# A change to a kernel

A Trainium2 kernel in raw Bass. Each change is traced through the code before it is run; then its result is given, and at the end why.

## The inputs

From the reference program:

~~~python
D_MODEL = 1024
BATCH = 1
SEQ = 256
DEPTH = 2
HGRN_HEADS = 4
HGRN_DIM = 128
HGRN_WIDTH = HGRN_HEADS * HGRN_DIM
RET_HEADS = 4
RET_DIM = 128
RET_WIDTH = RET_HEADS * RET_DIM
SWA_Q_HEADS = 8
SWA_KV_HEADS = 2
SWA_DIM = 64
SWA_Q_WIDTH = SWA_Q_HEADS * SWA_DIM
SWA_KV_WIDTH = SWA_KV_HEADS * SWA_DIM
WINDOW = 128
SWA_BLOCK = 128
N_BRANCHES = 3
CHUNK = 64
ROPE_THETA = 10000.0
N_MEM = 256
X_HEADS = 4
X_DIM = D_MODEL // X_HEADS
PEER_HEADS = 8
PEER_N_KEYS = 128
PEER_N_EXPERTS = PEER_N_KEYS * PEER_N_KEYS
PEER_TOPK = 16
PEER_QDIM = 256
PEER_HALF = PEER_QDIM // 2
PEER_TOK_BLOCK = 128
EPS = 1e-6
NEG_BIG = -1e30
TINY = 1e-30
IN_SIZES = (HGRN_WIDTH,) * 4 + (RET_WIDTH,) * 4 + (SWA_Q_WIDTH, SWA_KV_WIDTH, SWA_KV_WIDTH, N_BRANCHES * D_MODEL)
IN_COLS = int(sum(IN_SIZES))
IN_SPLITS = tuple(int(c) for c in np.cumsum(IN_SIZES)[:-1])
kernel_name = 'hybrid_hgrn2_retnet_swa_peer'
_drawn_inputs = setup_inputs
def setup_inputs(seed: int = 0) -> dict:
    key = jax.random.key(seed)
    ks = jax.random.split(key, 24)
    f32 = jnp.float32
    nrm = lambda k, shape, scale: jax.random.normal(k, shape, f32) * scale
    gain = lambda k, shape: 1.0 + 0.02 * jax.random.normal(k, shape, f32)
    offset = jax.random.randint(ks[2], (BATCH, 1), 0, 4096, dtype=jnp.int32)
    positions = offset + jnp.arange(SEQ, dtype=jnp.int32)[None, :]
    return {
        'x': nrm(ks[0], (BATCH, SEQ, D_MODEL), 1.0),
        'mem': nrm(ks[1], (BATCH, N_MEM, D_MODEL), 1.0),
        'positions': positions,
        'ln_mix': gain(ks[3], (DEPTH, D_MODEL)),
        'w_in': nrm(ks[4], (DEPTH, D_MODEL, IN_COLS), D_MODEL ** -0.5),
        'lb_param': nrm(ks[5], (DEPTH, HGRN_WIDTH), 1.0),
        'hgrn_norm': gain(ks[6], (DEPTH, HGRN_WIDTH)),
        'swa_sinks': nrm(ks[7], (DEPTH, SWA_Q_HEADS), 0.5),
        'w_br_hgrn': nrm(ks[8], (DEPTH, HGRN_WIDTH, D_MODEL), HGRN_WIDTH ** -0.5),
        'w_br_ret': nrm(ks[9], (DEPTH, RET_WIDTH, D_MODEL), RET_WIDTH ** -0.5),
        'w_br_swa': nrm(ks[10], (DEPTH, SWA_Q_WIDTH, D_MODEL), SWA_Q_WIDTH ** -0.5),
        'w_out': nrm(ks[11], (DEPTH, D_MODEL, D_MODEL), D_MODEL ** -0.5),
        'ln_xq': gain(ks[12], (DEPTH, D_MODEL)),
        'ln_xkv': gain(ks[13], (DEPTH, D_MODEL)),
        'w_xq': nrm(ks[14], (DEPTH, D_MODEL, D_MODEL), D_MODEL ** -0.5),
        'w_xk': nrm(ks[15], (DEPTH, D_MODEL, D_MODEL), D_MODEL ** -0.5),
        'w_xv': nrm(ks[16], (DEPTH, D_MODEL, D_MODEL), D_MODEL ** -0.5),
        'w_xo': nrm(ks[17], (DEPTH, D_MODEL, D_MODEL), D_MODEL ** -0.5),
        'ln_ffn': gain(ks[18], (DEPTH, D_MODEL)),
        'peer_wq': nrm(ks[19], (DEPTH, D_MODEL, PEER_HEADS * PEER_QDIM), D_MODEL ** -0.5),
        'peer_keys': nrm(ks[20], (DEPTH, 2, PEER_HEADS, PEER_N_KEYS, PEER_HALF), PEER_HALF ** -0.5),
        'peer_u': nrm(ks[21], (DEPTH, PEER_N_EXPERTS, D_MODEL), D_MODEL ** -0.5),
        'peer_v': nrm(ks[22], (DEPTH, PEER_N_EXPERTS, D_MODEL), PEER_HEADS ** -0.5),
        'ln_final': gain(ks[23], (D_MODEL,)),
    }
def setup_inputs(seed=0):
    import zlib
    import numpy as np
    out = dict(_drawn_inputs(seed))
    spreads = {}
    factors = {'swa_sinks': 4.165, 'ln_xq': 3.651, 'ln_xkv': 3.042, 'ln_final': 2.904}
    for name, (base, spread) in spreads.items():
        noise = np.random.default_rng([zlib.crc32(name.encode()), seed]).standard_normal(out[name].shape)
        drawn = base * np.exp(spread * noise) if base else spread * noise
        out[name] = jnp.asarray(drawn.astype(out[name].dtype))
    for name, factor in factors.items():
        out[name] = (out[name] * factor).astype(out[name].dtype)
    return out
~~~

## The kernel

This version passes the check below. Parts that the changes do not touch are left out, as marked.

~~~python
from contextlib import ExitStack
import numpy as np
import concourse.bass as bass
from concourse import mybir
ALU = mybir.AluOpType
ACT = mybir.ActivationFunctionType
AX = mybir.AxisListType
F32 = mybir.dt.float32
F32R = mybir.dt.float32r
BF16 = mybir.dt.bfloat16
I32 = mybir.dt.int32
U32 = mybir.dt.uint32
P = 128
D = 1024
KC = D // P
T = 256
NT = T // P
DEPTH = 2
# ... lines 19 to 21 left out
HEADS = 4
SWA_DIM = 64
# ... lines 24 to 27 left out
NK = 128
SLOTS = 4
AHEAD = 96
BATCH = 4
# ... lines 32 to 42 left out
G_RQ, G_RK, G_RV, G_RG, G_SQ, G_SKV, G_HF, G_HQ, G_HI, G_HG = range(10)
# ... lines 44 to 53 left out
GROUPS = G_TAIL + N_TAIL
T_RQ, T_RV, T_RG, T_SQ, T_SKV, T_HF, T_HQ, T_HI, T_HG, T_GATE = 0, 8, 10, 14, 18, 20, 24, 28, 30, 34
# ... lines 56 to 59 left out
SQUARES = KC + KC + KC // 2
GATES_OF = (0, KC, 2 * KC)
HALF, QUARTER = 64, 32
RET_HALF = P // 2
LEVELS = (0, 1, 2, 4, 8, 16, 32, 64, 128)
def lay_constants():
# ... lines 66 to 71 left out
    def rotation(dim):
        r = np.zeros((P, P), f)
        for p in range(P):
            half = (p % dim) < dim // 2
# ... lines 76 to 101 left out
def build(nc, a):
    ctx = ExitStack()
    with ctx:
# ... lines 105 to 107 left out
        def sem(name):
            if name not in sems:
                sems[name] = ctx.enter_context(nc.semaphore(name))
            return sems[name]
        x = sb("x", [P, KC, T])
        ring = sb("ring", [P, SLOTS, D])
        w_hi = sb("w_hi", [P, SLOTS, D], F32R)
        w_lo = sb("w_lo", [P, SLOTS, D], F32R)
        h_r = sb("h_r", [P, 2, KC, T], F32R)
        with nc.sbuf_tensor("o_r", [P, 6144], F32R) as o_r:
# ... lines 118 to 120 left out
        ident = sb("ident", [P, P])
        iota = sb("iota", [P, P], BF16)
        iota_f = sb("iota_f", [P, P])
        ones = sb("ones", [P, P])
# ... lines 125 to 131 left out
        low = sb("low", [P, HEADS])
        oml = sb("oml", [P, HEADS])
        eps_pair = sb("eps", [P, 2])
        eps, spare = eps_pair[:, 0:1], eps_pair[:, 1:2]
        rinv = sb("rinv", [P, T])
# ... lines 137 to 144 left out
        def part(at, *shape, dt=F32, of=arena):
            n = int(np.prod(shape)) // (2 if dt is BF16 else 1)
            v = of[:, at:at + n]
            if of is arena and dt is not F32:
                v = v.bitcast(dt)
            if len(shape) == 1:
                return v
            names = "abcd"[:len(shape)]
            return v.rearrange(f"p ({' '.join(names)}) -> p {' '.join(names)}",
                               **{k: n for k, n in zip(names, shape)})
# ... lines 155 to 194 left out
        square = part(14592, KC, T)
# ... lines 196 to 224 left out
        y_rows = part(0, NT, D)
# ... lines 226 to 233 left out
        u_r = [part(0, KC, T, of=o_r), part(2048, KC, T, of=o_r)]
        v_r = [part(6144, KC, T, of=arena_r), part(8192, KC, T, of=arena_r)]
        hr = [h_r[:, 0], h_r[:, 1]]
        gated_r = [part(0, 2, T, of=o_r), part(512, 2, T, of=o_r)]
        bank = ctx.enter_context(nc.psum_tensor("banks", [P, 8, 512], F32))
# ... lines 239 to 259 left out
        def tile_out(n):
            return bank[:, 4 + n % 2, 0:T]
# ... lines 262 to 265 left out
            return bank[:, 2 + i % 2, 0:4 * n].rearrange("p (j b m) -> p j b m", j=HEADS * NT, m=LEVELS[i])
        def level_rows(i):
            n = max(2 * LEVELS[i], QUARTER)
# ... lines 269 to 274 stand in the diff
            return pview(6 - 4 * parity, 2, "p (t u b) -> p t u b", t=BATCH, u=2)
        def batches_of(q):
            n = BATCHES // MIXED
# ... lines 278 to 282 left out
        def loaded(eng, g, s):
            eng.wait_ge(sem(f"slot{s}_loaded"), (g + 1) * 16)
        def used(eng, g, s):
            eng.wait_ge(sem(f"slot{s}_used"), g + 2)
        block = ctx.enter_context(nc.Block())
        @block.sync
        def _(sp):
            sp.dma_start(lbp, a["lb"]).then_inc(sem("lb_loaded"), 16)
            sp.dma_start(smalls[:, :, :], a["small"]).then_inc(sem("small_loaded"), 16)
            def load(g, s):
                sp.dma_start(ring[:, s, :], a["stream"][bass.ds(g * SLOTS + s, 1)].rearrange("a p n -> (a p) n")
                             ).then_inc(sem(f"slot{s}_loaded"), 16)
# ... lines 295 to 298 left out
            for dst, src in ((freq[:, :], a["c_freq"]), (ident[:, :], a["c_ident"]), (iota_f[:, :], a["c_iota"])):
                sp.dma_start(dst, src).then_inc(sem("consts"), 16)
            load(0, 2)
            load(0, 3)
            def refill(g, s):
                sp.wait_ge(sem(f"low{s}"), g)
                load(g, s)
            for l in range(DEPTH):
                def gate_tile(j, parity):
                    sp.wait_ge(sem("multiplied"), l * NK + j * GB - GB)
                    sp.dma_start(gate_tiles[:, parity], a["gates"][:, :, bass.ds(j * GB, GB), :].rearrange("c p b t -> p c b t")
                                 ).then_inc(sem(f"gate{parity}_loaded"), 16)
# ... lines 311 to 315 left out
                for parity in range(2):
                    sp.wait_ge(sem(f"gates_kept{parity}"), l * 128 + 144)
# ... lines 318 to 348 left out
            for t, half, made, at in ((0, 0, "final", 1), (0, 1, "final", 2), (1, 0, "final_act", 1), (1, 1, "final", 3)):
                sp.wait_ge(sem(made), at)
# ... lines 351 to 354 left out
        N_CONST = 3 * 16
        @block.gpsimd
        def _(pool):
            def low_part(g, s):
                pool.wait_ge(sem(f"high{s}"), g + 1)
# ... lines 360 to 365 stand in the diff
                            low_part(l * GROUPS + g, s)
        @block.tensor
        def _(pe):
# ... lines 369 to 372 left out
            for s in range(SLOTS):
                pe.sem_inc(sem(f"slot{s}_used"), 1)
            def rms_sums(src, chunks, ready, at, out):
                pe.wait_ge(ready, at)
# ... lines 377 to 393 stand in the diff
                pe.matmul(bank[:, 6, 0:T], ones[:, :], square[:, 0, :], start=True, stop=True).then_inc(sem("summed"), 1)
            for l in range(DEPTH):
                def ev(name, n=1, per=1):
                    pe.wait_ge(sem(name), l * per + n)
                def settle():
                    pe.sem_inc(sem("pe_settled"), 1)
                def wait_tile(g, s):
                    pe.wait_ge(sem(f"low{s}"), l * GROUPS + g + 1)
                def bank_free(n):
                    pe.wait_ge(sem("bank_free"), l * TILES + n + 1)
                def all_free(n):
                    pe.wait_ge(sem("bank_free"), l * TILES + n + 2)
                def product3(out, lhs, rhs, first, last):
                    pe.matmul(out, lhs[0], rhs[0], start=first, stop=False)
                    pe.matmul(out, lhs[0], rhs[1], start=False, stop=False)
# ... lines 409 to 415 stand in the diff
                        if norm is not None:
                            ev("p_ready", norm * SLOTS + k // 2 + 1, 3 * SLOTS)
                        if parts:
# ... lines 419 to 425 stand in the diff
                        if pairs and k % 2 == 0:
                            ev(pairs, k // 2 + 1, KC // 2)
                        hi, lo = weights(s, k)
                        pe.matmul(wide_out(s), hi, src[:, :, k, :], start=(k == 0), stop=False)
                        m = pe.matmul(tile_out(s), lo, src[:, 0, k, :], start=False, stop=(k == KC - 1))
                    return m
                def wide_tile(g, s, n, src, pairs=None):
                    wait_tile(g, s)
                    bank_free(n)
                    wide_chunks(s, src, range(KC), pairs).then_inc(sem(f"slot{s}_used"), 1)
                def token_group(g, n, src):
                    for s in range(SLOTS):
                        wait_tile(g, s)
                        for t in range(NT):
# ... lines 440 to 445 left out
                            if t:
                                m.then_inc(sem(f"slot{s}_used"), 1)
                            elif s == SLOTS - 1:
                                m.then_inc(sem("token_half"), 1)
                def group(g, n, tile, src):
                    for s in range(SLOTS):
                        tile(g, s, n + s, src)
                def groups(g0, count, n0, tile, src):
# ... lines 454 to 465 stand in the diff
                group(G_RG, T_RG, feature_tile, hr)
                ev("ret_roped")
                for pair in range(HEADS // 2):
# ... lines 469 to 479 left out
                for s in range(2, SLOTS):
                    wait_tile(G_SKV, s)
                    pe.sem_inc(sem(f"slot{s}_used"), 1)
# ... lines 483 to 486 left out
                def weighted(values, scores, out0):
                    for hd in range(HEADS):
                        o = pview(out0, 2, "p (h t) -> p h t", h=HEADS)[:, hd, :]
                        v = values[:, :, hd * P:(hd + 1) * P]
                        first, across, second = scores(hd)
# ... lines 492 to 542 left out
                if l == 0:
                    rms_sums(square, KC, sem("mem_squared"), 1, bank[:, 6, 0:T]).then_inc(sem("mem_summed"), 1)
# ... lines 545 to 601 left out
                def branch_group(b):
# ... lines 603 to 605 left out
                    for s in range(SLOTS):
# ... lines 607 to 612 left out
                        m.then_inc(sem(f"slot{s}_used"), 1)
# ... lines 614 to 623 left out
                for s, chunks in ((0, range(KC - 2)), (1, range(KC - 2)), (0, range(KC - 2, KC)), (1, range(KC - 2, KC))):
# ... lines 625 to 628 left out
                    if KC - 1 in chunks:
                        m.then_inc(sem(f"slot{s}_used"), 1)
# ... lines 631 to 672 left out
                def key_scores(i, r):
                    pe.wait_ge(sem("bank_free"), l * TILES + T_WQ + (i * 2 + r + 1) * SLOTS + 2)
# ... lines 675 to 684 left out
                for i in range(2):
                    for r in range(2):
                        for k in range(SLOTS):
                            first = (i, r) == (0, 0)
                            feature_tile(G_WQ + i * 2 + r, k, T_WQ + (i * 2 + r) * SLOTS + k, v_r if first else hr,
                                         norm=2 if (i, r, k) == (0, 1, 0) else None, parts="v_ready" if first and k == 0 else None)
# ... lines 691 to 697 left out
                def up(g, s, b, parity):
                    wait_tile(g, s)
                    pe.wait_ge(sem("up_free"), l * NK + b + 1)
                    for k in range(KC):
                        m = product3(tile_out(parity), weights(s, k), [v[:, k, :] for v in hr], k == 0, k == KC - 1)
                    m.then_inc(sem(f"slot{s}_used"), 1)
                def up_wide(g, s, b, parity):
                    wait_tile(g, s)
                    pe.wait_ge(sem("up_free"), l * NK + b + 1)
# ... lines 707 to 710 left out
                    m.then_inc(sem(f"slot{s}_used"), 1)
# ... lines 712 to 743 left out
                ev("spread_free", BATCHES + 2, BATCHES)
                if l + 1 == DEPTH:
                    for t in range(NT):
# ... lines 747 to 760 stand in the diff
                    pe.wait_ge(sem("gated"), l * NK + n + 1)
                    down_part(s, parity, 0, first).then_inc(sem("down_half"), 1)
                    down_part(s, parity, 1, first).then_inc(sem(f"slot{s}_used"), 1)
                def main(i, first):
                    for r in range(2):
                        up_wide(G_MAIN + i, 2 * r, AHEAD + i * 2 + r, r)
                        down(G_MAIN + i, 2 * r + 1, i * 2 + r, r, first and r == 0)
                settle()
                main(0, l + 1 < DEPTH)
                with pe.Fori(1, N_MAIN) as i:
                    main(i, False)
                settle()
                with pe.Fori(0, N_TAIL - 1) as i:
                    for s in range(SLOTS):
# ... lines 775 to 797 stand in the diff
                loaded(act, g, s)
                act.activation(w_hi[:, s, :], ring[:, s, :], ACT.Copy).then_inc(sem(f"high{s}"), 1)
            act.sem_inc(sem("bank_free"), 2)
# ... lines 801 to 804 left out
            for parity in range(2):
                act.sem_inc(sem(f"gates_kept{parity}"), 16)
# ... lines 807 to 809 left out
            def squares(b):
                act.activation(square[:, 2 * b:2 * b + 2, :], x[:, 2 * b:2 * b + 2, :], ACT.Square
                               ).then_inc(sem("squared"), 1)
            def unscaled_high(b, gain):
                for k in (2 * b, 2 * b + 1):
                    act.activation(u_r[0][:, k, :], x[:, k, :], ACT.Copy, scale=gain[:, k:k + 1]).then_inc(sem("u_high"), 1)
            high_part(0, 0)
            act.wait_ge(sem("small_loaded"), 16)
# ... lines 818 to 827 stand in the diff
                act.activation(rinv[:, :], bank[:, b, 0:T], ACT.Sqrt, bias=eps[:, :], scale=1.0 / D
                               ).then_inc(sem("rooted"), 1)
            for l in range(DEPTH):
                def ev(name, n=1, per=1):
                    act.wait_ge(sem(name), l * per + n)
                def copied(n):
                    act.wait_ge(sem("bank_free"), l * TILES + n + 2)
                def split_next(g, s):
                    used(act, l * GROUPS + g, s)
                    high_part(l * GROUPS + g + 1, s)
                def parts(src, dst, made, at, per, done):
                    ev(made, at, per)
                    act.activation(dst, src, ACT.Copy).then_inc(sem(done), 1)
                def pair_high(n, b):
                    parts(pair_of(b), hr[0][:, 2 * b:2 * b + 2, :], "p_made", n * SLOTS + b + 1, 3 * SLOTS, "p_high")
# ... lines 843 to 848 stand in the diff
                    if t < SLOTS:
                        pair_high(0, t)
                    if t == SLOTS:
                        for dst, src in ((decay, a["c_decay"]), (level_mask, a["c_level"]), (window, a["c_window"])):
                            act.dma_start(dst, src).then_inc(sem("tables"), 16)
                        act.dma_start(mem, a["mem"]).then_inc(sem("mem_loaded"), 16)
                def evac(g, s, dst):
                    used(act, l * GROUPS + g, s)
                    act.activation(dst, tile_out(s).rearrange("p (a t) -> p a t", a=dst.shape[1]), ACT.Copy
                                   ).then_inc(sem("bank_free"), 1)
                    high_part(l * GROUPS + g + 1, s)
                def evac_low(g, s, dst):
                    used(act, l * GROUPS + g, s)
                    act.activation(dst, wide_out(s)[:, 1:2, :], ACT.Copy).then_inc(sem("low_out"), 1)
# ... lines 863 to 874 left out
                def token_half(t, g, n, dst):
# ... lines 876 to 879 left out
                    act.activation(dst(t), bank[:, 4 + t, :], ACT.Copy).then_inc(sem("bank_free"), 1)
# ... lines 881 to 929 left out
                if l == 0:
                    act.wait_ge(sem("mem_loaded"), 16)
                    act.activation(square, mem, ACT.Square).then_inc(sem("mem_squared"), 1)
# ... lines 933 to 1012 left out
                def square_of(k, n):
                    act.wait_ge(sem("bank_free"), l * TILES + n + k + 3)
                    act.activation(square[:, k, :] if k else fold, x[:, k, :], ACT.Square).then_inc(sem("squared"), 1)
# ... lines 1016 to 1060 left out
                for i in range(2):
                    for s in range(SLOTS):
                        split_next(G_XO + i, s)
                        k = i * SLOTS + s
                        act.wait_ge(sem("bank_free"), l * TILES + T_XO + k + 3)
# ... lines 1066 to 1088 left out
                def gelu(g, s, parity, slot):
                    used(act, l * GROUPS + g, s)
                    act.activation(actv[:, slot, :] if isinstance(slot, int) else
                                   actv[:, bass.ds(slot, 1), :].rearrange("p a t -> p (a t)"),
                                   tile_out(parity), ACT.Gelu).then_inc(sem("up_free"), 1)
# ... lines 1094 to 1134 left out
                def gated_high(m, parity):
                    act.wait_ge(sem("multiplied"), l * NK + m + 1)
# ... lines 1137 to 1142 left out
                def gelu_whole(n, r):
                    act.wait_ge(sem("up_whole"), l * (NK - AHEAD) + n + 1)
                    act.activation(actv[:, TURN + n, :] if isinstance(n, int) else
                                   actv[:, bass.ds(TURN + n, 1), :].rearrange("p a t -> p (a t)"),
                                   tile_out(r), ACT.Gelu).then_inc(sem("up_free"), 1)
# ... lines 1148 to 1159 left out
                def tail(i, last):
                    for s in range(SLOTS):
                        if not (last and s == SLOTS - 1):
                            gated_high(NK - AHEAD + i * SLOTS + s + 1, (s + 1) % 2)
                        if not last:
                            split_next(G_TAIL + i, s)
                with act.Fori(0, N_TAIL - 1) as i:
                    tail(i, False)
                tail(N_TAIL - 1, True)
# ... lines 1169 to 1175 stand in the diff
                if l + 1 == DEPTH:
                    ev("down_half", NK, NK)
                    act.activation(square[:, 0:4, :].rearrange("p k t -> p (k t)"), row_sum(0), ACT.Square,
                                   accum_out=rsum[:, 0:1]).then_inc(sem("row_squared"), 1)
# ... lines 1180 to 1186 stand in the diff
                    act.activation(rsum[:, 3:4], rsum[:, 1:2], ACT.Identity, bias=eps[:, :], scale=1.0 / D
                                   ).then_inc(sem("row_squared"), 1)
                    for s in range(SLOTS):
                        used(act, l * GROUPS + GROUPS - 1, s)
                    act.activation(square[:, 6:8, :].rearrange("p k t -> p (k t)"), bank[:, 3, :], ACT.Square,
                                   accum_out=rsum[:, 2:3]).then_inc(sem("row_squared"), 1)
                    act.wait_ge(sem("row_squared"), 4)
                    act.activation(mx[:, 1:2], rsum[:, 2:3], ACT.Sqrt, bias=rsum[:, 3:4], scale=1.0 / D
                                   ).then_inc(sem("row_rooted"), 1)
                    act.wait_ge(sem("row_scale"), 1)
                    act.wait_ge(sem("row_gained"), 1)
# ... lines 1198 to 1207 stand in the diff
                for b in range(KC // 2):
                    ev("x_added", b + 1, 4)
                    if l + 1 < DEPTH:
                        unscaled_high(b, small)
                    if b:
                        squares(b - 1)
                squares(KC // 2 - 1)
        @block.vector
        def _(dve):
# ... lines 1217 to 1223 left out
            dve.memset(ones[:, :], 1.0).then_inc(sem("setup_dve"), 1)
# ... lines 1225 to 1244 left out
            def low_whole(g, s):
                dve.wait_ge(sem(f"high{s}"), g + 1)
                dve.tensor_tensor(w_lo[:, s, :], ring[:, s, :], w_hi[:, s, :], ALU.subtract).then_inc(sem(f"low{s}"), 1)
            def unscaled_low(k, gain, at):
                dve.wait_ge(sem("u_high"), at + k + 1)
                dve.scalar_tensor_tensor(u_r[1][:, k, :], x[:, k, :], gain[:, k:k + 1], u_r[0][:, k, :],
                                         ALU.mult, ALU.subtract).then_inc(sem("u_ready"), 1)
# ... lines 1252 to 1255 left out
                dve.wait_ge(sem(f"x{k // 2 * 2}_loaded"), 16)
                unscaled_low(k, smalls[:, 0, 0:KC], 0)
            low_whole(0, 1)
# ... lines 1259 to 1267 stand in the diff
            def invert(n):
                dve.wait_ge(sem("rooted"), n + 1)
                dve.reciprocal(rinv[:, :], rinv[:, :]).then_inc(sem("inverted"), 1)
                dve.wait_ge(sem("inverted"), n + 1)
            chained = [0]
            for l in range(DEPTH):
# ... lines 1274 to 1277 left out
                def ev(name, n=1, per=1):
                    dve.wait_ge(sem(name), l * per + n)
                def settle():
                    dve.sem_inc(sem("settled"), 1)
                def out_of_banks(n):
                    dve.wait_ge(sem("bank_free"), l * TILES + n + 2)
                def low_of(dst, src, hi, high, at, per, done):
                    ev(high, at, per)
                    dve.tensor_tensor(dst, src, hi, ALU.subtract).then_inc(sem(done), 1)
# ... lines 1287 to 1295 left out
                def angle(n, dst, quarter):
                    link(dve.tensor_scalar(turn, ang, 1 / two_pi, quarter, ALU.mult, ALU.add))
                    link(dve.tensor_scalar(turn, turn, magic, None, ALU.add))
                    link(dve.tensor_scalar(turn, turn, magic, None, ALU.subtract))
                    link(dve.scalar_tensor_tensor(red, turn, -c1, ang, ALU.mult, ALU.add))
                    link(dve.scalar_tensor_tensor(red, turn, -c2, red, ALU.mult, ALU.add))
                    link(dve.scalar_tensor_tensor(red, turn, -c3, red, ALU.mult, ALU.add))
# ... lines 1303 to 1313 stand in the diff
                        ins = dve.scalar_tensor_tensor(pair_of(b)[:, c, :], x[:, k, :], gain[:, k:k + 1], rinv_p,
                                                       ALU.mult, ALU.mult)
                    ins.then_inc(sem("p_made"), 1)
# ... lines 1317 to 1327 stand in the diff
                pair_low(0, 0)
                scaled_pair(2, gain["mix"])
                first_evac(3)
                pair_low(0, 1)
                scaled_pair(3, gain["mix"])
                first_evac(4)
                pair_low(0, 2)
                ev("rope_tables", 32, 32)
                link(dve.tensor_copy(posf, posi))
# ... lines 1337 to 1424 left out
                def halves(v, m):
# ... lines 1426 to 1493 left out
                def gate_branch(b, tiles=range(SLOTS)):
                    g0 = GATES_OF[b]
                    ev("gates_ready", b + 1, 3)
                    for s in tiles:
# ... lines 1498 to 1501 left out
                        if b == 0:
                            dve.tensor_tensor(o, y, g, ALU.mult).then_inc(sem("bank_free"), 1)
                        else:
                            dve.tensor_tensor(g, y, g, ALU.mult).then_inc(sem("bank_free"), 1)
# ... lines 1506 to 1518 left out
                summed = pview(6, 2, "p (h t) -> p h t", h=HEADS)
# ... lines 1520 to 1533 left out
                    dve.wait_ge(sem("squared"), l * SQUARES + KC // 2 + n * KC + k + 1)
# ... lines 1535 to 1543 left out
                    dve.tensor_tensor(o, o, tile_out(k), ALU.add).then_inc(sem("bank_free"), 1)
# ... lines 1545 to 1557 left out
                    dve.tensor_tensor(dst[:, k, :], tile_out(k), dst[:, k, :], ALU.add).then_inc(sem("bank_free"), 1)
# ... lines 1559 to 1676 left out
                def one_hots(i, j, parity):
# ... lines 1678 to 1681 left out
                    for t in range(BATCH):
                        at = bass.ds(i * P + j * BATCH + t, 1)
# ... lines 1684 to 1689 left out
                def spread_out(i, j, parity):
                    dve.wait_ge(sem("table_high"), l * BATCHES + i * (BATCHES // MIXED) + j + 1)
                    table = table_out(parity).rearrange("p t u b -> p u b t")
                    at = j % per_chunk * BATCH
                    chunk = stage[:, j // per_chunk % 2, :, at:at + BATCH]
                    dve.tensor_tensor(chunk, chunk, table[:, 1], ALU.add).then_inc(sem("spread_free"), 1)
                def low_part(g, s):
                    dve.wait_ge(sem(f"high{s}"), l * GROUPS + g + 1)
                    dve.tensor_tensor(w_lo[:, s, :], ring[:, s, :], w_hi[:, s, :], ALU.subtract
                                      ).then_inc(sem(f"low{s}"), 1)
                settle()
                for i in range(MIXED):
                    dve.wait_ge(sem("sel_turned_out"), l * NT + i + 1)
                    at = bass.ds(i * P, P)
# ... lines 1704 to 1706 left out
                    dve.tensor_copy(w_first, w_head_r[:, at]).then_inc(sem("weights_split"), 1)
# ... lines 1708 to 1715 left out
                def multiply(m, slot, parity, b):
                    a3 = actv[:, slot, :] if isinstance(slot, int) else \
                        actv[:, bass.ds(slot, 1), :].rearrange("p a t -> p (a t)")
                    if not (isinstance(m, int) and m == 0):
                        dve.wait_ge(sem("gated"), l * NK + m)
# ... lines 1721 to 1723 left out
                def gated_low(m, parity):
                    dve.wait_ge(sem("gated_high"), l * NK + m + 1)
                    dve.tensor_tensor(gated_r[1][:, parity, :], product, gated_r[0][:, parity, :],
                                      ALU.subtract).then_inc(sem("gated"), 1)
# ... lines 1728 to 1730 left out
                dve.wait_ge(sem("up_free"), l * NK + AHEAD + 2)
# ... lines 1732 to 1734 left out
                def add_up(n, r):
                    dve.wait_ge(sem("up_low"), l * (NK - AHEAD) + n + 1)
                    dve.tensor_tensor(tile_out(r), tile_out(r), low_half[:, r, :], ALU.add).then_inc(sem("up_whole"), 1)
# ... lines 1738 to 1753 left out
                def tail(i, last):
                    for r in range(16):
                        s, g = r % 4, G_TAIL + i * 4 + r // 4
                        n = NK - AHEAD + i * 16 + r
                        if not (last and r == 15):
                            used(dve, l * GROUPS + g - (s == 0), (s - 1) % 4)
                            dve.wait_ge(sem("up_free"), l * NK + n + 4)
# ... lines 1761 to 1771 left out
                if l + 1 == DEPTH:
# ... lines 1773 to 1782 left out
                    dve.tensor_tensor(square[:, 0:2, :].rearrange("p k t -> p (k t)"), bank[:, 2, :], gfin[:, 0:512], ALU.mult
                                      ).then_inc(sem("row_gained"), 1)
                    dve.wait_ge(sem("row_rooted"), 2)
                    dve.reciprocal(mx[:, 1:2], mx[:, 1:2]).then_inc(sem("row_scale"), 1)
                    dve.wait_ge(sem("row_scale"), 1)
# ... lines 1788 to 1802 stand in the diff
                    if b + 1 < KC // 2:
                        add_y(b + 1)
# ... lines 1805 to 1814 stand in the diff
    from concourse.bass_utils import run_bass_kernel_spmd
    f = np.float32
# ... lines 1817 to 1819 left out
    def tiles(w):
# ... lines 1821 to 1826 left out
    pair = np.concatenate([np.r_[j * SWA_DIM:(j + 1) * SWA_DIM, (j + 4) * SWA_DIM:(j + 5) * SWA_DIM] for j in range(4)])
    halves = np.concatenate([np.r_[h * P + s * RET_HALF:h * P + (s + 1) * RET_HALF]
# ... lines 1829 to 1837 left out
        for g, part in ((G_RQ, rq[:, halves]), (G_RK, rk[:, halves]), (G_RG, rg), (G_SQ, sq[:, pair]), (G_HF, hf), (G_HQ, hq),
                        (G_HG, hg), (G_GATE, gl[:, :late]), (G_LATE, gl[:, late:]), (G_XK, w_xk[l]), (G_OUT, w_out[l]),
                        (G_XQ, w_xq[l]), (G_XO, w_xo[l]), (G_WQ, peer_wq[l])):
            put(g, tiles(np.asarray(part)))
        for g, part in ((G_RV, rv), (G_HI, hi), (G_XV, w_xv[l])):
            put(g, token_tiles(np.asarray(part)))
        for s, part in enumerate((sv, sk, sk, sk)):
            put(G_SKV, tiles(part), s)
        for b, part in enumerate((w_br_ret[l], np.asarray(w_br_swa[l])[pair], w_br_hgrn[l])):
# ... lines 1847 to 1879 left out
~~~

## The check

Each version is built for the chip and then run in the instruction-level simulator with its race detector on. The run must end, and the outputs must be finite and agree with the reference within bounds. A version can fail by a data race, a semaphore race, a deadlock, NaN or inf, wrong values, a read of memory that it has not written, or a refusal by the build. The simulator fills memory that was never written with NaN and refuses most reads of bytes that still belong to an earlier tile.

## Change 1, to the kernel above

~~~diff
--- before.py
+++ after.py
@@ -269,6 +269,10 @@
             return [slice(p0, p0 + n) for p0 in range(0, P, n)]
         def row_sum(t):
             return bank[:, 2 * t:2 * t + 2, :].rearrange("p b n -> p (b n)")
+        def second_out(n):
+            return bank[:, 4 + n % 2, T:2 * T]
+        def turned(b):
+            return bank[:, (6, 7, 0, 1)[b], :]
         def wide_out(n):
             return bank[:, 4 + n % 2, :].rearrange("p (u t) -> p u t", u=2)
         def table_out(parity):
@@ -360,6 +364,8 @@
                 pool.tensor_tensor(w_lo[:, s, :], ring[:, s, :], w_hi[:, s, :], ALU.subtract
                                    ).then_inc(sem(f"low{s}"), 1)
             for l in range(DEPTH):
+                if l:
+                    low_part(l * GROUPS, 2)
                 for g0, g1 in ((1, G_GATE), (G_GATE + 1, G_MAIN)):
                     with pool.Fori(g0, g1) as g:
                         for s in range(SLOTS):
@@ -377,17 +383,10 @@
                 for k in range(chunks):
                     m = pe.matmul(out, ones[:, :], src[:, k, :], start=(k == 0), stop=(k == chunks - 1))
                 return m
-            def rms_pairs(at, b=6):
-                for k in range(KC):
-                    if k % 2 == 0:
-                        pe.wait_ge(sem("squared"), at + k // 2 + 1)
-                    m = pe.matmul(bank[:, b, 0:T], ones[:, :], square[:, k, :], start=(k == 0), stop=(k == KC - 1))
-                m.then_inc(sem("summed"), 1)
             def folded_pairs(l):
-                for b, ready, at in ((0, "folded", 2 * l), (KC // 2 - 1, "squared", l * SQUARES + KC // 2)):
-                    pe.wait_ge(sem(ready), at)
-                    for k in (2 * b, 2 * b + 1):
-                        m = pe.matmul(bank[:, 0, 0:T], ones[:, :], square[:, k, :], start=(k == 0), stop=(k == KC - 1))
+                pe.wait_ge(sem("folded"), (l + 1) * (KC // 2 - 1))
+                for k in range(2):
+                    m = pe.matmul(bank[:, 0, 0:T], ones[:, :], square[:, k, :], start=(k == 0), stop=(k == 1))
                 m.then_inc(sem("summed"), 1)
             def folded_sum(n):
                 pe.wait_ge(sem("tiles_folded"), n + 1)
@@ -409,7 +408,7 @@
                     return pe.matmul(out, lhs[1], rhs[0], start=False, stop=last)
                 def weights(s, k):
                     return [w[:, s, k * P:(k + 1) * P] for w in (w_hi, w_lo)]
-                def feature_tile(g, s, n, src, norm=None, pairs=None, parts=None):
+                def feature_tile(g, s, n, src, norm=None, pairs=None, parts=None, out=None):
                     wait_tile(g, s)
                     bank_free(n)
                     for k in range(KC):
@@ -419,7 +418,8 @@
                             ev(parts, k + 1, KC)
                         if pairs and k % 2 == 0:
                             ev(pairs, k // 2 + 1, KC // 2)
-                        m = product3(tile_out(s), weights(s, k), [v[:, k, :] for v in src], k == 0, k == KC - 1)
+                        m = product3(tile_out(s) if out is None else out, weights(s, k), [v[:, k, :] for v in src],
+                                     k == 0, k == KC - 1)
                     m.then_inc(sem(f"slot{s}_used"), 1)
                 def wide_chunks(s, src, chunks, pairs):
                     for k in chunks:
@@ -454,12 +454,37 @@
                     settle()
                     with pe.Fori(0, count) as i:
                         group(g0 + i, n0 + i * SLOTS, tile, src)
+                def first_tiles(tiles):
+                    for t in tiles:
+                        pe.wait_ge(sem(f"{'low' if l else 'high'}{t}"), l * GROUPS + 1)
+                        bank_free(T_RQ + t)
+                    for b in range(KC // 2):
+                        pair = [(t, k) for t in tiles for k in (2 * b, 2 * b + 1)]
+                        pe.wait_ge(sem("u_high"), l * KC + 2 * b + 2)
+                        for t, k in pair:
+                            pe.matmul(tile_out(t), weights(t, k)[0], u_r[0][:, k, :], start=(k == 0), stop=False)
+                        if b == 0:
+                            for t in tiles:
+                                wait_tile(G_RQ, t)
+                        for t, k in pair:
+                            pe.matmul(tile_out(t), weights(t, k)[1], u_r[0][:, k, :], start=False, stop=False)
+                        pe.wait_ge(sem("u_ready"), l * KC + 2 * b + 2)
+                        for t, k in pair:
+                            m = pe.matmul(tile_out(t), weights(t, k)[0], u_r[1][:, k, :], start=False, stop=(k == KC - 1))
+                            if k == KC - 1:
+                                m.then_inc(sem(f"slot{t}_used"), 1)
                 settle()
-                for t in range(2 * SLOTS):
-                    feature_tile(G_RQ + t // SLOTS, t % SLOTS, T_RQ + t, u_r, parts=None if t else "u_ready")
-                    if t == 0:
-                        folded_pairs(l) if l else rms_pairs(0, 0)
-                        pe.wait_ge(sem("consts"), N_CONST)
+                if l:
+                    first_tiles((0, 1))
+                else:
+                    first_tiles((0,))
+                    feature_tile(G_RQ, 1, T_RQ + 1, u_r)
+                folded_pairs(l)
+                pe.wait_ge(sem("consts"), N_CONST)
+                for s in (2, 3):
+                    feature_tile(G_RQ, s, T_RQ + 1, u_r, out=second_out(s))
+                for s in range(SLOTS):
+                    feature_tile(G_RQ + 1, s, T_RQ + SLOTS + s, u_r)
                 ev("p_ready", SLOTS, 3 * SLOTS)
                 ev("rope_tables", 32, 32)
                 token_group(G_RV, T_RV, hr)
@@ -747,14 +772,12 @@
                         for k in range(KC):
                             pe.matmul(bank[:, 2 * t + k // 4, k % 4 * P:(k % 4 + 1) * P], x[:, k, t * P:(t + 1) * P],
                                       ident[:, :], is_transpose=True, start=(k % 4 == 0), stop=True, skip_group_check=True)
-                def down_part(s, parity, t, first=False, by_half=False):
-                    parts = [(u, v, half) for u, v in ((0, 0), (1, 0), (0, 1)) for half in range(2)]
-                    for u, v, half in sorted(parts, key=lambda p: p[2]) if by_half else parts:
-                        m = pe.matmul(bank[:, 2 * t + half, :], gated_r[v][:, parity, t * P:(t + 1) * P],
-                                      (w_hi, w_lo)[u][:, s, half * 512:(half + 1) * 512],
-                                      start=(first and (u, v) == (0, 0)), stop=True, skip_group_check=True)
-                        if by_half and half == 0 and v:
-                            m.then_inc(sem("first_columns"), 1)
+                def down_part(s, parity, t, first=False, halves=(0, 1)):
+                    for u, v in ((0, 0), (1, 0), (0, 1)):
+                        for half in halves:
+                            m = pe.matmul(bank[:, 2 * t + half, :], gated_r[v][:, parity, t * P:(t + 1) * P],
+                                          (w_hi, w_lo)[u][:, s, half * 512:(half + 1) * 512],
+                                          start=(first and (u, v) == (0, 0)), stop=True, skip_group_check=True)
                     return m
                 def down(g, s, n, parity, first=False):
                     wait_tile(g, s)
@@ -775,23 +798,27 @@
                         down(G_TAIL + i, s, NK - AHEAD + i * SLOTS + s, s % 2)
                 for s in range(2):
                     down(GROUPS - 1, s, NK - SLOTS + s, s % 2)
-                for s in range(2, SLOTS):
-                    wait_tile(GROUPS - 1, s)
-                    ev("gated", NK - SLOTS + s + 1, NK)
-                    down_part(s, s % 2, 0).then_inc(sem("down_half"), 1)
-                for s in range(2, SLOTS):
-                    last = l + 1 == DEPTH and s == SLOTS - 1
-                    down_part(s, s % 2, 1, by_half=last).then_inc(sem(f"slot{s}_used"), 1)
+                wait_tile(GROUPS - 1, 2)
+                ev("gated", NK - 1, NK)
+                down_part(2, 0, 0).then_inc(sem("down_half"), 1)
+                down_part(2, 0, 1, halves=(0,))
+                wait_tile(GROUPS - 1, 3)
+                ev("gated", NK, NK)
+                down_part(3, 1, 0).then_inc(sem("down_half"), 1)
+                down_part(2, 0, 1, halves=(1,)).then_inc(sem("slot2_used"), 1)
+                down_part(3, 1, 1, halves=(0,)).then_inc(sem("first_columns"), 1)
+                down_part(3, 1, 1, halves=(1,)).then_inc(sem("slot3_used"), 1)
                 if l + 1 < DEPTH:
                     pe.wait_ge(sem("up_free"), l * NK + NK + 2)
-                    for t in range(NT):
-                        for k in range(KC):
-                            if k % 4 == 0:
-                                ev(f"y_out{t}{k // 4}")
-                            m = pe.transpose(bank[:, 4 + k // 2, (k % 2) * T + t * P:(k % 2) * T + (t + 1) * P],
-                                             y_rows[:, t, k * P:(k + 1) * P], ident[:, :])
-                            if t and k % 2:
-                                m.then_inc(sem("y_turned"), 1)
+                    for b in range(KC // 2):
+                        for t in range(NT):
+                            if b % 2 == 0:
+                                ev(f"y_out{t}{b // 2}")
+                            for c in range(2):
+                                k = 2 * b + c
+                                m = pe.transpose(turned(b)[:, c * T + t * P:c * T + (t + 1) * P],
+                                                 y_rows[:, t, k * P:(k + 1) * P], ident[:, :])
+                        m.then_inc(sem("y_turned"), 1)
         @block.scalar
         def _(act):
             def high_part(g, s):
@@ -818,10 +845,9 @@
             for b in range(KC // 2):
                 act.wait_ge(sem(f"x{2 * b}_loaded"), 16)
                 unscaled_high(b, smalls[:, 0, 0:KC])
-                if b:
-                    squares(b - 1)
             high_part(0, 1)
-            squares(KC // 2 - 1)
+            for b in range(KC // 2):
+                squares(b)
             high_part(0, 2)
             def take_root(n, b=6):
                 act.wait_ge(sem("summed"), n + 1)
@@ -843,6 +869,8 @@
                 for dst, src in ((posi, a["pos"].partition_broadcast(P).rearrange("p a t -> p (a t)")), (rot, a["c_rot"])):
                     act.dma_start(dst, src).then_inc(sem("rope_tables"), 16)
                 split_next(-1, 3)
+                if l:
+                    act.activation(spare[:, :], eps[:, :], ACT.Sqrt)
                 take_root(l * 3, 0)
                 for t in range(2 * SLOTS):
                     split_next(G_RQ + t // SLOTS, t % SLOTS)
@@ -1169,7 +1197,8 @@
                 if l + 1 < DEPTH:
                     split_next(GROUPS - 1, 0)
                     split_next(GROUPS - 1, 1)
-                act.activation(spare[:, :], eps[:, :], ACT.Sqrt)
+                if l + 1 == DEPTH:
+                    act.activation(spare[:, :], eps[:, :], ACT.Sqrt)
                 def y_out(t, half):
                     act.activation(y_rows[:, t, half * 512:(half + 1) * 512], bank[:, 2 * t + half, :], ACT.Copy
                                    ).then_inc(sem(f"y_out{t}{half}"), 1)
@@ -1180,7 +1209,7 @@
                     act.wait_ge(sem("row_squared"), 1)
                     act.activation(mx[:, 0:1], rsum[:, 0:1], ACT.Sqrt, bias=eps[:, :], scale=1.0 / D
                                    ).then_inc(sem("row_rooted"), 1)
-                    act.wait_ge(sem("first_columns"), 1)
+                    ev("first_columns")
                     act.activation(square[:, 4:6, :].rearrange("p k t -> p (k t)"), bank[:, 2, :], ACT.Square,
                                    accum_out=rsum[:, 1:2]).then_inc(sem("row_squared"), 1)
                     act.wait_ge(sem("row_squared"), 2)
@@ -1198,10 +1227,10 @@
                     act.activation(y_rows[:, 1, 0:512], square[:, 0:2, :].rearrange("p k t -> p (k t)"), ACT.Copy,
                                    scale=mx[:, 1:2]).then_inc(sem("final_act"), 1)
                     continue
-                split_next(GROUPS - 1, 2)
                 ev("down_half", NK, NK)
                 y_out(0, 0)
                 y_out(0, 1)
+                split_next(GROUPS - 1, 2)
                 for s in range(SLOTS):
                     used(act, l * GROUPS + GROUPS - 1, s)
                 y_out(1, 1)
@@ -1259,9 +1288,11 @@
             def fold_pair(l, b):
                 dve.wait_ge(sem("squared"), l * SQUARES + b + 1)
                 if b > 1:
-                    dve.wait_ge(sem("folded"), 2 * l - 1)
+                    dve.wait_ge(sem("folded"), l * (KC // 2 - 1) + b - 1)
                 o = square[:, 0:2, :]
                 dve.tensor_tensor(o, o, square[:, 2 * b:2 * b + 2, :], ALU.add).then_inc(sem("folded"), 1)
+            for b in range(1, KC // 2):
+                fold_pair(0, b)
             low_whole(0, 2)
             dve.wait_ge(sem("consts"), N_CONST)
             link(dve.tensor_copy(iota[:, :], iota_f[:, :]))
@@ -1303,11 +1334,13 @@
                     link(dve.tensor_scalar(red_p, red, quarter * two_pi, pi, ALU.add, ALU.min))
                     dve.tensor_scalar(dst[:, n, :], red_p, -pi, None, ALU.max).then_inc(sem("angles"), 1)
                     ev("angles", 2 * n + (1 if quarter == 0 else 2), 4)
-                def scaled_evac(g, s, dst):
+                def scaled_evac(g, s, dst, src=None):
                     used(dve, l * GROUPS + g, s)
-                    dve.tensor_tensor(dst, tile_out(s), rinv[:, :], ALU.mult).then_inc(sem("bank_free"), 1)
+                    dve.tensor_tensor(dst, tile_out(s) if src is None else src, rinv[:, :], ALU.mult
+                                      ).then_inc(sem("bank_free"), 1)
                 def first_evac(t):
-                    scaled_evac(G_RQ + t // SLOTS, t % SLOTS, part(0, 2 * HEADS, T)[:, t, :])
+                    scaled_evac(G_RQ + t // SLOTS, t % SLOTS, part(0, 2 * HEADS, T)[:, t, :],
+                                second_out(t) if t in (2, 3) else None)
                 def scaled_pair(b, gain):
                     for c in range(2):
                         k = 2 * b + c
@@ -1317,11 +1350,11 @@
                 def pair_low(n, b):
                     low_of(hr[1][:, 2 * b:2 * b + 2, :], pair_of(b), hr[0][:, 2 * b:2 * b + 2, :], "p_high",
                            n * SLOTS + b + 1, 3 * SLOTS, "p_ready")
+                low_whole(l * GROUPS, 3)
                 invert(l * 3)
                 first_evac(0)
                 link(dve.tensor_copy(rinv_p, rinv[:, :]))
                 scaled_pair(0, gain["mix"])
-                low_whole(l * GROUPS, 3)
                 first_evac(1)
                 scaled_pair(1, gain["mix"])
                 first_evac(2)
@@ -1788,15 +1821,14 @@
                     scaled_row(1, 1)
                     continue
                 link(dve.tensor_copy(small[:, :], smalls[:, l + 1, :]))
-                for s in range(SLOTS - 1):
+                for s in range(2):
                     low_whole(l * GROUPS + GROUPS, s)
-                for s in range(SLOTS):
-                    used(dve, l * GROUPS + GROUPS - 1, s)
+                ev("first_columns")
                 dve.tensor_copy(y_rows[:, 1, 0:512], bank[:, 2, :]).then_inc(sem("y_out10"), 1)
                 def add_y(b):
                     ev("y_turned", b + 1, 4)
                     o = x[:, 2 * b:2 * b + 2, :]
-                    dve.tensor_tensor(o, o, bank[:, 4 + b, :].rearrange("p (c t) -> p c t", c=2), ALU.add
+                    dve.tensor_tensor(o, o, turned(b).rearrange("p (c t) -> p c t", c=2), ALU.add
                                       ).then_inc(sem("x_added"), 1)
                 add_y(0)
                 for b in range(KC // 2):
@@ -1805,10 +1837,9 @@
                     for k in (2 * b, 2 * b + 1):
                         if l + 1 < DEPTH:
                             unscaled_low(k, small, l * KC + KC)
-                    if b == KC // 2 - 2 and l + 1 < DEPTH:
-                        fold_pair(l + 1, 1)
                 if l + 1 < DEPTH:
-                    fold_pair(l + 1, 2)
+                    for b in range(1, KC // 2):
+                        fold_pair(l + 1, b)
 def kernel(x, mem, positions, ln_mix, w_in, lb_param, hgrn_norm, swa_sinks, w_br_hgrn, w_br_ret, w_br_swa, w_out,
            ln_xq, ln_xkv, w_xq, w_xk, w_xv, w_xo, ln_ffn, peer_wq, peer_keys, peer_u, peer_v, ln_final):
     import concourse.bacc as bacc
~~~

### Trace

1. Hunks in order.
- New views: `second_out(n)` is bank 4+n%2, columns 256:512; `turned(b)` is banks 6, 7, 0, 1.
- Pool: for l=1, `low_part(GROUPS, 2)` (waits `high2`, increments `low2`).
- PE: `rms_pairs` removed; `folded_pairs` waits `folded` ≥ 3(l+1) and sums two chunks into bank 0.
- `feature_tile` gains `out`; `first_tiles` interleaves tiles; tiles 2 and 3 write `second_out` under `bank_free(T_RQ+1)`.
- `down_part` takes `halves`; the tail is reordered; `first_columns` is now incremented in both layers.
- Transposes go b-outer into `turned(b)`.
- ACT: squares moved; the spare Sqrt moved; `ev("first_columns")`; `split_next(GROUPS-1, 2)` moved.
- DVE: three folds per layer; `low_whole(l*GROUPS, 3)` earlier; evacs 2, 3 read `second_out`; the tail waits `first_columns` in place of four `used`; `add_y` reads `turned(b)`.

2. `folded`. DVE makes three increments per layer. Layer 0: b=2 waits 1, b=3 waits 2, PE waits 3. Layer 1: b=2 waits 4, b=3 waits 5, PE waits 6. `squared` waits are l·20+b+1: 2, 3, 4 and 22, 23, 24; ACT gives 1..4 at the start, and the old layer-1 wait was 20+4=24, in agreement. All eight chunks end in `square[:, 0:2]`, so the sum is unchanged.

3. `low2` and `first_tiles`. DVE's tail now covers slots 0, 1; Pool's added call waits `high2` ≥ GROUPS+1, given by ACT's moved `split_next(GROUPS-1, 2)`, which waits `slot2_used` before rewriting `w_hi[:, 2]`. The count of `low2` stays one per group. For l=0 the hi matmuls follow `high0` ≥ 1, the lo ones `wait_tile`. `u_high` is waited at l·8+2b+2 (2..8, then 10..16), the same for `u_ready`; `unscaled_low` waits `u_high` at+k+1 with at=8, consistent. Tiles 0 and 1 are in banks 4 and 5, each with `start=(k == 0)` on its first matmul, so the interleaved groups do not share a zero region.

4. Tiles 2 and 3 against the evacs of tiles 0 and 1. `bank_free` starts at 2 (`act.sem_inc(sem("bank_free"), 2)`); `bank_free(n)` waits l·TILES+n+1. With l=0:
- evac of tile t makes the count t+3.
- Old: tile 2 waited 3 (evac 0 done), tile 3 waited 4 (evac 1 done).
- New: tiles 2 and 3 both wait `bank_free(T_RQ + 1)` = 2, met at the start.
Evac 0 is `used(dve, 0, 0)` then `tensor_tensor(dst, tile_out(0), rinv)`, reading bank 4 columns 0:256, after `invert(0)`. Tile 2 writes bank 4 columns 256:512 on all 128 partitions. Does anything order the two? PE before tile 2: `folded_pairs` (waits `folded`), `consts`, `wait_tile(G_RQ, 2)` (`low2` ≥ 1, from DVE's `low_whole(0, 2)`, which precedes evac 0), `bank_free` 2. DVE before evac 0: `low_whole(0, 3)`, `rooted` (after `summed`, issued before tile 2), `slot0_used`. None of these waits on `slot2_used`, and PE waits for no increment of evac 0. The PE write and the DVE read of bank 4 are unordered, on disjoint bytes.

5. Is that a fault? The Trainium skill, page "PSUM — Partial Sum Buffer", states that two engines touching the same bank and quadrant at once collide even on disjoint columns, and that guards must be by bank, not by address. Timing: `summed` fires just before tile 2 starts; ACT then runs `split_next(-1, 3)`, the root; DVE the reciprocal, then evac 0. Tiles 2 and 3 hold 24 matmuls each, in banks 4 and 5. Evac 0 can fall within tile 2, and evac 1 (bank 5 columns 0:256, after `scaled_pair(0)`) is likewise unordered with tile 3's writes to bank 5 columns 256:512. The `start=True` of tile 2 clears only bits, and tile 0's group is finished, so the data of tile 0 survives.

6. Tiles 4 onward. `feature_tile(G_RQ+1, s, 4+s)` waits 5+s. Tile 4 (bank 4, 0:256) waits 5 = evac 2 done, which follows evac 0 on DVE; tile 5 waits 6 = evac 3; tile 7 waits 8 = evac 5. These close on `bank_free`.

7. PE tail, l=0. Order: slot 2 banks 0, 1 (`down_half`), slot 2 bank 2, slot 3 banks 0, 1 (`down_half`), slot 2 bank 3 (`slot2_used`), slot 3 bank 2 (`first_columns`), slot 3 bank 3 (`slot3_used`). The same page says matmuls complete in program order, so `slot2_used` covers all reads of slot 2, and `first_columns` follows the last write of bank 2. DVE's copy of bank 2 runs beside writes to bank 3, a different bank. `down_half` still totals NK. ACT's `ev("first_columns")` has per=1, n=1, so l=1 waits 2; DVE at l=0 waits 1. Each wait is met by one increment.

8. Removed `used(dve, …)` waits. They covered the copy of bank 2, now under `first_columns`; DVE's later work follows `y_turned`, which comes after all down matmuls on PE.

9. Transposes. b=0 waits `y_out00`, `y_out10` and writes bank 6; b=1 bank 7; b=2 waits `y_out01`, `y_out11` and writes bank 0; b=3 bank 1. ACT's reads of banks 0 and 1 end with `y_out00` and `y_out01`, both waited by then. Chunks k=0..3 lie in columns 0:512 of `y_rows`, k=4..7 in 512:1024, matching the waits. `y_turned` gives 1..4, and `add_y(b)` waits b+1, reading one bank while PE writes the next. Banks 6, 7 were also written before (4+k//2 reached 7).

10. Layer 1 start. `first_tiles((0, 1))` writes banks 4, 5 while `add_y` reads 7, 0, 1: no overlap, and `up_free` was waited before the transposes. `folded_pairs(1)` writes bank 0 after `folded` 6, which follows all `add_y` via `squared` 24 and `x_added`. In layer 1 step 4 repeats: tiles 2, 3 wait TILES+2, met before evac 0.

11. Deadlock check. ACT at the start: four `unscaled_high`, `high_part(0, 1)`, squares, `high_part(0, 2)`; DVE: lows, folds, `low_whole(0, 2)`; then `low_whole(0, 3)` needs `high3`, given by `split_next(-1, 3)` before `take_root`. For l=1 that needs `slot3_used` of layer 0's tail, already given. No cycle. The spare Sqrt reads `eps`, writes `spare`, in different layers from the other spare write; its ordering against earlier writes of `spare` lies in lines left out.

12. Weighing. Counts, values and liveness close. One thing stays open: tiles 2 and 3 write the upper columns of banks 4 and 5 with no semaphore against DVE's reads of the lower columns by evacs 0 and 1. The bytes are disjoint, so a byte-only detector would let it through, and the Trainium skill does not say how the simulator treats it; the hardware rule makes it a bank conflict, met first in layer 0 just after `summed`. The forecast is a PSUM bank conflict reported as a data race.

Verdict before the run: it fails with a data race (chance of passing: 36 in 100).

### Result

The version failed with a data race.

~~~text
PsumBankConflict: PSUM bank conflict (core 0): DVE READ(banks) and the earlier PE WRITE(banks) both use PSUM bank 4, partitions 0-31, and nothing orders them: the earlier instruction is PE instruction #98 and engine DVE is only synchronized with PE instructions through #74.
Prior Instruction I-1042 :  PE Matmult out=[dt.float32@banks_set+2304:[[4096, 128], [1, 256]]] in=[dt.float32r@o_r_set+1792:[[6144, 128], [1, 256]], dt.float32r@w_lo_set+2944:[[4096, 128], [1, 128]]] start_tensor_calc=False stop_tensor_calc=True tile_size=(128, 128) tile_position=(0, 0)  update:S[slot2_used]++1
Current Instruction I-15516 : DVE TensorTensor wait:S[slot0_used]>=2 out=[dt.float32@arena_set:[[27392, 128], [1, 256]]] in=[dt.float32@banks_set+2048:[[4096, 128], [1, 256]], dt.float32@rinv_set:[[256, 128], [1, 256]]] op=AluOpType.mult  update:S[bank_free]++1
~~~

## Trying a fix

Steps 4 and 5 found it: PE #98 is tile 2's write to bank 4 at +2304, while DVE, synchronized only through #74, reads +2048 in evac 0. Tile 3 repeats this in bank 5. `second_out` must name banks apart from 4 and 5; later waits would undo the early start.

~~~diff
--- before.py
+++ after.py
@@ -271,5 +271,5 @@
             return bank[:, 2 * t:2 * t + 2, :].rearrange("p b n -> p (b n)")
         def second_out(n):
-            return bank[:, 4 + n % 2, T:2 * T]
+            return bank[:, 2 + n % 2, 0:T]
         def turned(b):
             return bank[:, (6, 7, 0, 1)[b], :]
~~~

Tiles 2 and 3 move to banks 2 and 3, so evacs 0 and 1 meet no PE write. In layer 1 PE has already waited `y_out10` and `y_out11`, the last reads there. Tiles 4 and 5 wait for evacs 2 and 3 before PE goes on. The risk is a left-out early user of these banks, or a second fault in the reordered tail that the stop in layer 0 hid; both look less likely than a pass. Chance of passing: 80 in 100.

The patched version failed with a data race.

~~~text
RaceCondition: Single-core race (core 0)
WRITE(banks) without proper synchronization with prior op READ(banks) which is DVE instruction #44, but this WRITE is only synchronized with DVE instructions through #40.
Prior Instruction I-15526 : DVE TensorTensor wait:S[slot2_used]>=2 out=[dt.float32@arena_set+512:[[27392, 128], [1, 256]]] in=[dt.float32@banks_set+1024:[[4096, 128], [1, 256]], dt.float32@rinv_set:[[256, 128], [1, 256]]] op=AluOpType.mult  update:S[bank_free]++1
[cut]
~~~

### A second try, on top of the first

The bank conflict is gone, but the first patch fell short: bank 2 has a second user. DVE #44 is evac 2, reading +1024. The writer is cut. PE is past evac 2 from tile 4 on, so it is likely DVE's `scaled_pair(2, ...)`, with the left-out `pair_of` in banks 2 and 3. Counting back from #44, two writes of pair 1, evac 1, then #40, the last write of pair 0; `pair_low(0, 0)` waits `p_high`, which ACT gives after that `p_made`. DVE's order alone does not cover the read. Evac 2 brings `bank_free` to l*TILES+5, evac 3 to +6; `out_of_banks` with n=3 and n=4 waits for exactly these. Pair 3 has the same slip. Banks 6 and 7 may hold `rinv_p`, so waits are safer.

~~~diff
--- before.py
+++ after.py
@@ -1360,7 +1360,9 @@
                 first_evac(2)
                 pair_low(0, 0)
+                out_of_banks(T_RQ + 3)
                 scaled_pair(2, gain["mix"])
                 first_evac(3)
                 pair_low(0, 1)
+                out_of_banks(T_RQ + 4)
                 scaled_pair(3, gain["mix"])
                 first_evac(4)
~~~

Each added wait asks for an increment that an earlier DVE evac makes, so it cannot deadlock, and ACT's later `bank_free` increments come after it. Pairs 2 and 3 then follow the evac reads, and those follow the PE writes through `slot2_used` and `slot3_used`. The risk is that `pair_of` or `rinv_p` lies otherwise than inferred, or that the reordered tail hides a fault not yet reached. Chance of passing: 77 in 100.

The patched version passed the check.

The run confirms that both faults are gone in the simulator; the patched version was not run on a chip. The patch cures them: tiles 2 and 3 stay early, on banks apart from evacs 0 and 1. It gives up issuing pairs 2 and 3 before evacs 2 and 3 complete. That `pair_of` uses banks 2 and 3 is a guess at left-out lines. That the wait before `scaled_pair(3, gain["mix"])` is needed is not proven by these runs.

## Why change 1 failed

The rule that decides the first fault: two engines may not use one PSUM bank × quadrant unordered, even on disjoint columns. The first message reports a breach of it, and the Trainium skill, page "PSUM — Partial Sum Buffer", states it for trn2: when the accesses overlap in time, the run ends with status 1004 and readers mostly get wrong data. A chip would be harmed too if the two accesses overlap in time (not run). Before the change, `bank_free(n)` with tile 2's and tile 3's own n protected these lines.

The second fault came with the first patch. The writer is not printed; it is likely `scaled_pair(2, gain["mix"])`, and the pass with the two `out_of_banks` waits agrees with that. On that reading its rule is that, in this check, a write by DVE to bytes that DVE read before also needs a wait or an explicit drain between the two, since the queue order of DVE does not count as one. The runs do not show whether a chip would go wrong on this second fault; for it, the waits are only known to satisfy the check.

The trace in hindsight. Step 4 decided it, with step 5's bank rule; the counts hold (wait 2 against the old 3 and 4; 24 matmuls per tile). The first result settles step 12's doubt: between two engines in PSUM the detector works by bank and quadrant, so disjoint bytes do not help.

Step 11 is false in "in different layers from the other spare write": `if l:` and `if l + 1 == DEPTH:` both select l=1. Step 5's "ACT then runs `split_next(-1, 3)`" misorders: that call stands before `take_root`'s wait on `summed` and need not follow it. Neither affects the outcome.

Steps 9 and 11 rested partly on left-out lines (other users of banks 6, 7; earlier writes of `spare`). The patched version keeps the transposes in banks 6, 7, 0 and 1 and the moved Sqrt, and it passed with them.

To carry over. When a change puts a matmul output in the unused columns of a PSUM bank and lowers its wait, check that semaphores still order it against every other engine's access to that bank in the same 32-partition quadrants; disjoint columns do not separate them. When a repair moves the output to another bank, check that bank's next writer too, even one on the engine that reads the output.
